# A change to a kernel

A Trainium2 kernel in Tile. Each change is traced through the code before it is run; then its result is given, and at the end why.

## The inputs

From the reference program:

~~~python
D_MODEL = 1024
BATCH = 1
SEQ = 256
DEPTH = 2
HEAD_DIM = 64
N_HEADS = 4
BRANCH_WIDTH = N_HEADS * HEAD_DIM
N_BRANCHES = 4
Q_BLOCK = 128
RMS_EPS = 1e-6
DSW_PATTERNS = ((128, 1), (512, 4), (2048, 16))
MLA_Q_RANK = 192
MLA_KV_RANK = 128
MLA_NOPE_DIM = 64
MLA_ROPE_DIM = 32
MLA_V_DIM = 64
ROPE_THETA = 10000.0
NSA_CMP_BLOCK = 32
NSA_CMP_STRIDE = 16
NSA_CMP_HIDDEN = 128
NSA_SEL_BLOCK = 64
NSA_TOP_N = 16
NSA_WINDOW = 512
NSA_KV_DIM = 64
NSA_FORCE_SCORE = 1e9
N_ALIBI_HEADS = 8
D_IN = sum(w for _, w in IN_SPLITS)
N_MIXERS = 2
N_ATTN_LAYERS = (DEPTH + 1) // 2
N_RWKV_LAYERS = DEPTH // 2
DA_HEADS = 8
DA_HEAD_DIM = D_MODEL // (2 * DA_HEADS)
DA_QBLOCK = 128
RMS_EPS_2 = 1e-5
RW_HEAD = 64
RW_HEADS = D_MODEL // RW_HEAD
RW_DECAY_LORA = max(32, int(round(1.8 * D_MODEL ** 0.5 / 32)) * 32)
RW_AAA_LORA = max(32, int(round(1.8 * D_MODEL ** 0.5 / 32)) * 32)
RW_MV_LORA = max(32, int(round(1.3 * D_MODEL ** 0.5 / 32)) * 32)
RW_GN_EPS = 64e-5
MOE_GROUPS = 4
def setup_inputs(seed=0):
    out = dict(first_inputs(seed))
    for name, value in second_inputs(seed + 1).items():
        if name != "x":
            out[name + "_2"] = value
    return out
def setup_inputs(seed=0):
    import zlib
    import numpy as np
    out = dict(_drawn_inputs(seed))
    spreads = {}
    factors = {'mla_q_norm': 7.563,
     'mla_kv_norm': 4.418,
     'nsa_b1': 8.0,
     'nsa_b2': 6.786,
     'b_merge': 8.0,
     'attn_subln_g_2': 6.259,
     'rw_w1_2': 8.0,
     'rw_w2_2': 8.0,
     'rw_a0_2': 5.66,
     'rw_k_k_2': 8.0,
     'rw_k_a_2': 7.034,
     'rw_lnx_g_2': 22.492,
     'rw_lnx_b_2': 24.318,
     'moe_rg_b_2': 8.0,
     'moe_re_b_2': 8.0}
    for name, (base, spread) in spreads.items():
        noise = np.random.default_rng([zlib.crc32(name.encode()), seed]).standard_normal(out[name].shape)
        drawn = base * np.exp(spread * noise) if base else spread * noise
        out[name] = __import__('jax').numpy.asarray(drawn.astype(out[name].dtype))
    for name, factor in factors.items():
        out[name] = (out[name] * factor).astype(out[name].dtype)
    return out
~~~

## The kernel

This version passes the check below. Parts that the changes do not touch are left out, as marked.

~~~python
import math
from contextlib import ExitStack
import numpy as np
import concourse.bass as bass
import concourse.tile as tile
from concourse import mybir
F32 = mybir.dt.float32
F32R = mybir.dt.float32r
I32 = mybir.dt.int32
AF = mybir.ActivationFunctionType
OP = mybir.AluOpType
AX = mybir.AxisListType
PSUM = bass.MemoryType.PSUM
D = 1024
S = 256
NEG = 1.0e30
SPLITS = (
    ("a_q", 256), ("a_k", 256), ("a_v", 256), ("a_gate", 256),
    ("b_cq", 192), ("b_ckv", 128), ("b_kpe", 32), ("b_gate", 256),
    ("c_q", 256), ("c_kc", 64), ("c_vc", 64), ("c_ks", 64),
    ("c_vs", 64), ("c_kw", 64), ("c_vw", 64), ("c_g", 12),
    ("c_gate", 256),
    ("d_q", 256), ("d_k", 256), ("d_v", 256), ("d_gate", 256),
)
def _kn(w):
    k, n = w.shape
    return w.reshape(k // 128, 128, n).transpose(1, 0, 2)
def _col(v):
    return np.ascontiguousarray(v.reshape(-1, 128).T)
# ... lines 30 to 35 left out
NAMES_A = ["q0", "k0", "v0", "v1", "q1", "k1", "q2", "k2", "v2", "v3", "q3", "k3", *_four("wo")]
NAMES_R = ("lw0", "lw1", *_four("v"), *_four("r"), "lg2", *_four("k"), *_four("wo"))
BASE_A = 2 * len(NAMES1)
BASE_R = BASE_A + len(NAMES_A)
def _block1_layer(inp, l):
# ... lines 41 to 70 left out
    def put(name, a):
        vec[:a.shape[0], V1[name]:V1[name] + a.shape[1]] = a
# ... lines 73 to 81 left out
    put("pos", np.tile(inp["nsa_pos"][l].transpose(2, 0, 1).reshape(64, 64), (2, 1)))
    return ch, vec
NR_A, NR_B, NR_C = 6, (7, 7), (4, 4)
WB, WB_R = 3, 2
C1 = {}
FMB = 7
DBG = None
# ... lines 89 to 94 left out
    def add(name, a):
        nonlocal off
        a = np.ascontiguousarray(a, np.float32).reshape(128, -1)
        C1[name] = (off, a.shape[1])
        blocks.append(a)
        off += a.shape[1]
# ... lines 101 to 130 left out
COLS = ("fng", "ln1_g0", "ln1_b0", "ln2_g0", "ln2_b0", "ln1_g1", "ln1_b1")
ROWS = ("fng", "ln1_g0", "ln1_b0", "ln2_g0", "ln2_b0", "ln1_g1", "ln1_b1", "ln2_g1", "ln2_b1", "lnx_g", "lnx_b")
# ... lines 133 to 150 left out
def _tables3():
    blocks, off = [], 0
    def add(name, a):
        nonlocal off
        a = np.ascontiguousarray(a, np.float32).reshape(128, -1)
        C3[name] = (off, a.shape[1])
        blocks.append(a)
        off += a.shape[1]
    s, t = np.arange(128)[:, None] % 64, np.arange(64)[None, :]
    same = np.arange(128)[:, None] // 64 == np.arange(128)[None] // 64
# ... lines 161 to 166 left out
    add("jt1", np.tile(join(1)[:64].T, (2, 1)))
# ... lines 168 to 176 left out
def _attn_layer(inp):
    w = inp["attn_w_qkv_2"][0]
    wo = inp["attn_w_o_2"][0]
    un = lambda w, j: _kn(w[:, 256 * j:256 * j + 256]).reshape(128, 2048)
    ws = {"q": w[:, :D], "k": w[:, D:2 * D], "v": w[:, 2 * D:]}
    ch = {f"{n}{i}": un(a, i) for n, a in ws.items() for i in range(4)}
    ch |= {f"wo{i}": _kn(wo[256 * i:256 * i + 256]).reshape(128, 2048) for i in range(4)}
    return [ch[n] for n in NAMES_A]
NSTAT = 4
NCH, NLIVE, NFRONT, KAHEAD, NZ = 3, 3, 14, 3, 2
NBIG = 3
C2 = {}
SHIFT = 1024.0
def _tables2():
    blocks, off = [], 0
    def add(name, a):
        nonlocal off
        a = np.ascontiguousarray(a, np.float32).reshape(128, -1)
        C2[name] = (off, a.shape[1])
        blocks.append(a)
        off += a.shape[1]
# ... lines 198 to 204 left out
    add("bonc", np.tile(bon, 4)[:, None])
    add("natc", np.tile(31.0 - np.arange(32), 4)[:, None])
# ... lines 207 to 212 left out
def layout(inp):
# ... lines 214 to 226 left out
    vec2[:, 0:8] = _col(np.tile(inp["attn_subln_g_2"][0], 8))
# ... lines 228 to 256 left out
class K:
    def __init__(self, ctx, tc, A):
        self.tc, self.nc, self.A = tc, tc.nc, A
        nc = self.nc
        pool = lambda name, bufs, **k: ctx.enter_context(tc.tile_pool(name=name, bufs=bufs, **k))
        self.cst = pool("cst", 1)
        self.ring = pool("ring", NR_A)
# ... lines 264 to 268 left out
        self.nhalf = self.cst.tile([128, 16], F32, name="nhalf")
        nc.vector.memset(self.nhalf, -0.5)
    def dbg(self, name, ap):
        if DBG is None:
            return
        shape = list(ap.shape)
        d = self.nc.dram_tensor("dbg_" + name, shape, F32, kind="ExternalOutput").ap()
        DBG.append("dbg_" + name)
        self.nc.sync.dma_start(d, ap)
    def tab(self, name):
        o, n = C1[name]
        return self.tabt[:, o:o + n]
    def pst(self, shape, dtype, name, tag, bufs=None):
        tag = self.pstags.get(tag, tag)
        return self.ps.tile(shape, dtype, name=name, tag=tag, bufs=self.psbufs[tag])
    def use_psum(self, pool, bufs, tags={}):
        self.ps, self.psbufs, self.pstags = pool, bufs, tags
    def mm_ps(self, tag="mm"):
        return self.pst([128, 2, 256], F32, name="mm", tag=tag)
    def row(self, pool, name, tag="row", c=slice(0, D)):
        n = c.stop - c.start
        t = pool.tile([128, n], F32, name="row", tag=tag, bufs={"u": 1}.get(tag[0], 2))
        i = ROWS.index(name)
        self.nc.sync.dma_start(t, self.A["rows"][i:i + 1, c].to_broadcast([128, n]))
        return t
    def col(self, name):
        i = 96 + 8 * COLS.index(name)
        return self.vec2[:, i:i + 8]
    def ln_stats(self, pool, u, n):
        nc = self.nc
        V = nc.vector
        st = pool.tile([128, 2, D // n, 6], F32, name="lnst", tag="lnst")
        def stats(i, ts=(0, 1)):
            for t in ts:
                h, c = divmod(n * i, 512)
                V.bn_stats(st[:, t, i, :], u[t][h][:, c:c + n])
        def end(x, final=None, late=False):
            mv = pool.tile([128, 2, 2], F32, name="lnmv", tag="lnmv")
            nb = pool.tile([128, 2], F32, name="lnnb", tag="lnnb")
            r = pool.tile([128, 2], F32, name="lnr", tag="lnr")
# ... lines 309 to 340 left out
    def skip(self, acc, x, start):
        for t in range(2):
            for h in range(2):
                self.nc.tensor.matmul(acc[t][h], self.alpha, x[:, t, 512 * h:512 * h + 512], start=start, stop=False,
                                      skip_group_check=True)
    def turn(self, x, out, tag):
        nc = self.nc
        for k2 in range(4):
            ps = self.mm_ps(tag)
            for j in range(2):
                for t in range(2):
                    f = 128 * (2 * k2 + j)
                    nc.tensor.transpose(ps[:, j, 128 * t:128 * t + 128], x[:, t, f:f + 128], self.ident)
            for j in range(2):
                self.rescale(out(2 * k2 + j), ps[:, j], 2 * k2 + j, j)
    def rescale(self, out, src, kk, vector):
        nc = self.nc
        if self.aff is None:
            (nc.vector.tensor_copy if vector else nc.scalar.copy)(out, src)
            return
        g, b = (self.col(n)[:, kk:kk + 1] for n in self.aff)
        if vector:
            nc.vector.tensor_scalar(out, src, g, b, op0=OP.mult, op1=OP.add)
        else:
            nc.scalar.activation(out, src, AF.Identity, scale=g, bias=b)
    def affine(self, x, rows, engine):
        if self.aff is None:
            return
        g, b = rows(self.aff)
        for t in range(2):
            engine.tensor_mul(x[:, t], x[:, t], g)
            engine.tensor_add(x[:, t], x[:, t], b)
    def load(self, i):
        w = self.ring.tile([128, 2048], F32, name="w", tag="w")
        self.nc.sync.dma_start(w, self.A["wd"][i])
        return w
    def split(self, pool, src, n, tag, bufs, shape=None):
        nc = self.nc
        hi = pool.tile([128, n], F32R, name=tag + "h", tag=tag + "h", bufs=bufs)
        lo = pool.tile([128, n], F32R, name=tag + "l", tag=tag + "l", bufs=bufs)
        v = (lambda a: a) if shape is None else (lambda a: a.rearrange("p (k n) -> p k n", k=shape))
        nc.scalar.copy(v(hi), src)
        nc.vector.tensor_sub(v(lo), src, v(hi.bitcast(F32)))
        return hi, lo
    def parts_w(self, pool, w):
        return [lambda h=h: self.split(pool, w[:, 1024 * h:1024 * h + 1024], 1024, "w", self.wb) for h in range(2)]
# ... lines 387 to 389 left out
        def reach(p):
            while len(order) <= p and len(start) < len(names):
                n, mk = seq[len(start)]
                start[n] = len(order)
                order.extend(mk())
        def part(p):
            reach(p + self.wb - 1)
            for i in range(p, min(p + self.wb, len(order))):
                if i not in made:
                    made[i] = order[i]()
            return made[p]
        def unit(name):
            i = names.index(name)
            while name not in start:
                reach(len(order))
            p = start[name]
            reach(len(order))
            n = (start[names[i + 1]] if i + 1 < len(names) else len(order)) - p
            return (part(p + q) for q in range(n))
        return unit
    def mm3(self, out, st, mv, start, stop):
        nc = self.nc
        (sh, sl), (mh, ml) = st, mv
        nc.tensor.matmul(out, sh, mh, start=start, stop=False, skip_group_check=True)
        nc.tensor.matmul(out, sh, ml, start=False, stop=False, skip_group_check=True)
        nc.tensor.matmul(out, sl, mh, start=False, stop=stop, skip_group_check=True)
    def fm(self, ps, w, hT):
        hh, hl = hT
        for i, (wh, wl) in enumerate(w):
            wh, wl = (a.rearrange("p (k n) -> p k n", n=256) for a in (wh, wl))
            for j in range(2):
                c = slice(128 * j, 128 * j + 128)
                for kk in range(4):
                    k = 4 * i + kk
                    self.mm3(ps[:, j, :], (wh[:, kk, c], wl[:, kk, c]), (hh[:, k, :], hl[:, k, :]),
                             k == 0 and j == 0, k == 7)
    def tm(self, ps, w, hT):
        hh, hl = hT
        for i, (wh, wl) in enumerate(w):
            wh, wl = (a.rearrange("p (k n) -> p k n", n=256) for a in (wh, wl))
            for t in range(2):
                c = slice(128 * t, 128 * t + 128)
                for kk in range(4):
                    k = 4 * i + kk
                    self.mm3(ps[:, t, :], (hh[:, k, c], hl[:, k, c]), (wh[:, kk, :], wl[:, kk, :]),
                             k == 0 and t == 0, k == 7)
    def rstd(self, pool, ss, n, eps, cnt):
        nc = self.nc
        v = pool.tile([128, 16], F32, name="rsv", tag="rsv", bufs=4)
        r = pool.tile([128, 16], F32, name="rsr", tag="rsr", bufs=4)
        nc.vector.tensor_scalar(v[:, :cnt], ss, 1.0 / n, eps, op0=OP.mult, op1=OP.add)
        nc.gpsimd.tensor_tensor(r[:, :cnt], v[:, :cnt], self.nhalf[:, :cnt], op=OP.pow)
        return r[:, :cnt]
    def sumsq(self, junk, x, out):
        self.nc.scalar.activation(junk, x, AF.Square, accum_out=out)
    def split_T(self, pool, src, g, name, bufs=1):
        nc = self.nc
        hi = pool.tile([128, 8, 256], F32R, name=name + "h", tag=name + "h", bufs=bufs)
        lo = pool.tile([128, 8, 256], F32R, name=name + "l", tag=name + "l", bufs=bufs)
# ... lines 449 to 465 left out
def softmax_unit(k, pool, sp, strip, gate, norm=True):
    nc = k.nc
    sb = pool.tile([128, 384], F32, name="sb", tag="sb", bufs=3)
    st = pool.tile([128, 8], F32, name="sst", tag="sst", bufs=4)
# ... lines 470 to 484 left out
def transpose_p(k, pool, p, bufs=2):
    nc = k.nc
    ps = k.pst([128, 512], F32, name="ptp", tag="t")
    nc.tensor.transpose(ps[:, 0:128], p[:, 256:384], k.ident)
    nc.tensor.transpose(ps[:, 128:256], p[:, 0:128], k.ident)
    nc.tensor.transpose(ps[:, 256:384], p[:, 128:256], k.ident)
    pt = pool.tile([128, 384], F32, name="pt", tag="pt", bufs=bufs)
    nc.scalar.copy(pt, ps[:, :384])
    return pt
def scores(k, qT, kT):
    nc = k.nc
    sp = k.pst([128, 384], F32, name="sp", tag="s")
    nc.tensor.matmul(sp[:, 0:256], qT[:, 128:256], kT, start=True, stop=True)
    nc.tensor.matmul(sp[:, 256:384], qT[:, 0:128], kT[:, 0:128], start=True, stop=True)
    return sp
def pv(k, o, v0, v1, pt, start=True, stop=True):
    nc = k.nc
    nc.tensor.matmul(o, v0, pt[:, 0:256], start=start, stop=False, skip_group_check=not start)
    nc.tensor.matmul(o[:, 128:256], v1, pt[:, 256:384], start=False, stop=stop, skip_group_check=not start)
def block1_layer(k, P, l, x):
    nc, tc = k.nc, k.tc
    if True:
# ... lines 507 to 509 left out
        hbm = P.tile([128, 32], F32, name="hbm")
        nc.vector.tensor_scalar(hbm, v("bm", 32), 0.5, None, op0=OP.mult)
        ss = P.tile([128, 2], F32, name="ss")
        xs = P.tile([128, 2, D], F32, name="xs", tag="xs")
# ... lines 514 to 522 left out
        def mg(i, j):
            def make():
                if j == 0:
                    brs[i] = ld(f"br{i}")
                m = k.parts_w(P, ld(f"mg{i}{j}"))
                b = brs[i].rearrange("p (k n) -> p k n", k=2)[:, :, 256 * j:256 * j + 256]
                return m + [lambda: k.split(P, b, 512, "b", 2, 2)]
            return f"mg{i}{j}", make
# ... lines 531 to 538 left out
        def fm_unit(c, name, scale=None):
            ps = k.mm_ps()
            k.fm(ps, unit(c), hT)
            o = P.tile([128, 2, 256], F32, name=name, tag="fm", bufs=FMB)
            if scale is None:
                nc.scalar.copy(o, ps)
            else:
                nc.scalar.activation(o, ps, AF.Copy, scale=scale)
            return o
        def tm_unit(c):
            ps = k.mm_ps()
            k.tm(ps, unit(c), hT)
            return ps
# ... lines 552 to 554 left out
        bst = P.tile([128, 8], F32, name="bst")
        gc = P.tile([128, 2, 12], F32, name="gc")
        kpr = P.tile([128, 2, 32], F32, name="kpr")
        rc = tb("ropec").rearrange("p (t e) -> p t e", t=2)
        rs = tb("ropes").rearrange("p (t e) -> p t e", t=2)
        cqn = P.tile([128, 2, 192], F32, name="cqn")
# ... lines 561 to 567 left out
        kp2 = P.tile([128, 2, 32], F32, name="kp2")
# ... lines 569 to 574 left out
        cv = P.tile([128, 2, 128], F32, name="cv")
        nc.scalar.copy(cv, t2[:, :, 0:128])
        ckvn = P.tile([128, 2, 128], F32, name="ckvn")
# ... lines 578 to 583 left out
        av = P.tile([128, 2, 256], F32, name="av", tag="fm", bufs=FMB)
        nc.scalar.copy(av, avp)
        ys = {}
        def attend(i, o_ps):
            o = P.tile([128, 2, 256], F32, name=f"o{i}", tag="oy", bufs=2)
            nc.vector.tensor_copy(o, o_ps)
            ys[i] = o
            k.dbg(f"o{l}{i}", o)
        def o_tile():
            return k.pst([128, 2, 256], F32, name="o", tag="o")
        yT = {}
        mg = P.tile([128, 8, 256], F32, name="mg", tag="xs")
        def gate(i):
            ps = k.mm_ps()
            k.fm(ps, unit("g" + "abcd"[i]), hT)
            sg = P.tile([128, 2, 256], F32, name="sg", tag="g", bufs=3)
# ... lines 600 to 603 left out
            yh = P.tile([128, 2, 256], F32R, name=f"yh{i}", tag="yh", bufs=3)
            yl = P.tile([128, 2, 256], F32R, name=f"yl{i}", tag="yl", bufs=3)
# ... lines 606 to 608 left out
        def merge(i):
            for u4 in range(4):
# ... lines 611 to 620 left out
                tg = P.tile([128, 2, 256], F32, name="tg", tag="g", bufs=3)
# ... lines 622 to 643 left out
        cqT = P.tile([128, 2, 256], F32, name="cqT", tag="fm", bufs=FMB)
# ... lines 645 to 650 left out
        ckT = P.tile([128, 256], F32, name="ckT")
        nc.vector.tensor_scalar(ckT, cT[:, 0, :], v("kvn", 1), None, op0=OP.mult)
        bk = [P.tile([128, 2, 256], F32, name=f"bk{i}", tag="fm", bufs=FMB) for i in range(2)]
# ... lines 654 to 656 left out
        qs = P.tile([128, 2, 4, 96], F32, name="qs")
        q2 = P.tile([128, 4, 32], F32, name="q2")
# ... lines 659 to 672 left out
        bq = [P.tile([128, 2, 256], F32, name=f"bq{i}", tag="fm", bufs=FMB) for i in range(2)]
# ... lines 674 to 688 left out
        bv = P.tile([128, 2, 256], F32, name="bv", tag="fm", bufs=FMB)
# ... lines 690 to 703 left out
        cks = P.tile([128, 2, 256], F32, name="cks", tag="fm", bufs=FMB)
# ... lines 705 to 709 left out
        crh = P.tile([128, 2, 16, 15], F32, name="crh", tag="fm", bufs=FMB)
# ... lines 711 to 722 left out
        u = P.tile([128, 2, 16], F32, name="cu")
        u3 = P.tile([128, 2, 16], F32, name="cu3")
# ... lines 725 to 737 left out
        kcm = P.tile([128, 32], F32, name="kcm")
        vcm = P.tile([128, 4, 32], F32, name="vcm")
# ... lines 740 to 746 left out
        vblk = P.tile([128, 4, 64], F32, name="vblk")
# ... lines 748 to 756 left out
        scb = P.tile([128, 2, 4, 32], F32, name="scb")
        cst = P.tile([128, 2, 8], F32, name="cst")
# ... lines 759 to 777 left out
        cpt = P.tile([128, 256], F32, name="cpt")
# ... lines 779 to 783 left out
        for h in range(4):
            j, b = h // 2, 64 * (h % 2)
            for w in range(2):
                sp = scores(k, cq[b:b + 64, j, :], cks[b:b + 64, w, :])
                gt = P.tile([128, 2], F32, name="gt", bufs=2)
# ... lines 789 to 800 left out
        dv = P.tile([128, 2, 256], F32, name="dv", tag="fm", bufs=FMB)
# ... lines 802 to 804 left out
        for h2 in range(2):
            de = P.tile([128, 2, 384], F32, name="de", tag="de", bufs=2)
# ... lines 807 to 816 left out
            for h in (2 * h2, 2 * h2 + 1):
# ... lines 818 to 829 left out
                at = P.tile([128, 384], F32, name="at", tag="pt", bufs=2)
# ... lines 831 to 839 left out
        mh = P.tile([128, 8, 256], F32R, name="mh", tag="hTh")
        ml = P.tile([128, 8, 256], F32R, name="ml", tag="hTl")
# ... lines 842 to 850 left out
def final_norm(k, P, x):
    nc = k.nc
    ss = P.tile([128, 2], F32, name="fss")
    xs = P.tile([128, D], F32, name="fjunk")
    for t in range(2):
        k.sumsq(xs, x[:, t, :], ss[:, t:t + 1])
    r = k.rstd(P, ss, D, 1e-6, 2)
    nc.scalar.activation(x[:, 0, :], x[:, 0, :], AF.Copy, scale=r[:, 0:1])
    nc.vector.tensor_scalar(x[:, 1, :], x[:, 1, :], r[:, 1:2], None, op0=OP.mult)
    k.aff = "fng"
ALPHA = 4.0 ** 0.25
def attn_layer(k, P, x):
    nc = k.nc
    causal = P.tile([128, 256], F32, name="causal")
    o, n = C1["causal"]
    nc.scalar.dma_start(causal, k.A["tab"][:, o:o + n])
    lam = P.tile([128, 4, 64], F32, name="lam")
    nc.scalar.dma_start(lam, k.A["lam"][0:1, :].to_broadcast([128, 256]).rearrange("p (a b) -> p a b", a=4))
    lj = P.tile([128, 64], F32, name="lj")
    ls = P.tile([128, 4], F32, name="ls")
# ... lines 871 to 877 left out
    sub = P.tile([128, 8], F32, name="sub")
# ... lines 879 to 885 left out
    ojunk = P.tile([128, 128], F32, name="ojunk")
# ... lines 887 to 912 left out
    for i in range(4):
        ps = k.mm_ps()
        k.fm(ps, unit(f"q{i}"), xT)
        q = P.tile([128, 2, 256], F32, name="q", tag="fm", bufs=6)
# ... lines 917 to 919 left out
        kk = P.tile([128, 2, 256], F32, name="kk", tag="fm", bufs=6)
        nc.scalar.copy(kk, ps)
        if i % 2 == 0:
            for h in range(2):
                ps = k.mm_ps()
                k.tm(ps, unit(f"v{i + h}"), xT)
                v = P.tile([128, 2, 256], F32, name="v", tag="v", bufs=3)
# ... lines 927 to 929 left out
        o = P.tile([128, 2, 256], F32, name="os", tag="os", bufs=4)
        oss = P.tile([128, 2, 2], F32, name="oss", tag="oss", bufs=4)
# ... lines 932 to 955 left out
    oT = [P.tile([128, 8, 256], F32R, name="oT", tag="xT" + n) for n in "hl"]
# ... lines 957 to 960 left out
def plan():
    big = list(range(NSTAT, NSTAT + NBIG))
    mid = list(range(NSTAT + NBIG, 32))
    groups = [[(r, 64) for r in range(NSTAT)]]
    while big or mid:
        if big and len(groups) % 2:
            groups.append([(mid.pop(0), 64), (mid.pop(0), 64), (big.pop(0), 128)])
        else:
            groups.append([(mid.pop(0), 64) for _ in range(min(4, len(mid)) - (len(mid) == 5))])
    return groups
class Moe:
    def __init__(self, k, P, l, x):
        self.k, self.P, self.l, self.x = k, P, l, x
        self.nload = 0
        self.rings = [(k.ring2, "w2", NR_B[l]), (k.ring, "w", NR_A), (P, "w3", NR_C[l])]
        self.w = {}
    def slot(self):
        n = self.nload % sum(r[2] for r in self.rings)
        self.nload += 1
        for pool, tag, bufs in self.rings:
            if n < bufs:
                return pool.tile([128, 2048], F32, name="w", tag=tag, bufs=bufs)
            n -= bufs
    def unit(self, src):
        w = self.slot()
        self.k.nc.sync.dma_start(w, src)
        return w
    def rows(self, names):
        w, out = self.slot(), []
        for i, n in enumerate(names):
            j = ROWS.index(n)
            out.append(w[:, D * i:D * i + D])
            self.k.nc.sync.dma_start(out[-1], self.k.A["rows"][j:j + 1].to_broadcast([128, D]))
        return out
    def load(self, r, e):
        we = self.k.A["we"]
        if isinstance(e, int):
            self.w[r] = [self.unit(we[self.l, e, j]) for j in range(6)]
        else:
            self.w[r] = [self.unit(we[self.l, bass.ds(e, 1), j].rearrange("o p n -> (o p) n")) for j in range(6)]
    def tab(self, name):
        o, n = C2[name]
        return self.t2[:, o:o + n]
    def route(self):
# ... lines 1005 to 1009 left out
        ones = self.ones = P.tile([128, 128], F32, name="ones")
        nc.gpsimd.memset(ones, 1.0)
        one_r, before = (P.tile([128, 128], F32R, name=n) for n in ("oner", "bef"))
        nc.gpsimd.tensor_copy(one_r, ones)
        nc.gpsimd.tensor_copy(before, tb("before"))
        xT = P.tile([128, 8, 256], F32, name="xT", tag="xg", bufs=2)
# ... lines 1016 to 1023 left out
        lT = P.tile([128, 512], F32, name="lT", tag="a")[:, 0:256]
# ... lines 1025 to 1028 left out
        V = nc.vector
        sm = lambda name, *sh: P.tile([128, *sh], F32, name=name)
        bc = lambda a, n: a[:, :, None].to_broadcast([128, 2, n])
        wb = lambda name, n: tb(name)[:, None, :].to_broadcast([128, 2, n])
        def first(dst, e, mx, n, wname, tmp, tmx):
            V.tensor_tensor(tmp, e, bc(mx, n), op=OP.is_equal)
            V.tensor_mul(tmp, tmp, wb(wname, n))
            V.tensor_reduce(tmx, tmp, axis=AX.X, op=OP.max)
            V.tensor_tensor(dst, tmp, bc(tmx, n), op=OP.is_equal)
# ... lines 1038 to 1072 left out
        M, G = P.tile([128, 2, 4, 8], F32R, name="M"), sm("G", 2, 4, 8)
# ... lines 1074 to 1095 left out
    def route2(self):
# ... lines 1097 to 1102 left out
        q = P.tile([32, 2, 32], F32, name="rkt")
        c = P.tile([32, 1], F32, name="rkc")
        V.scalar_tensor_tensor(q[:, 0], self.cnt[0:32, 0:32], 32.0, tb("bonr")[0:32], op0=OP.mult, op1=OP.add)
        V.scalar_tensor_tensor(c, self.cnt[0:32, 32:33], 32.0, tb("bonc")[0:32], op0=OP.mult, op1=OP.add)
        self.pgT = P.tile([128, 2, 256], F32, name="pgT")
        V.tensor_copy(self.pgT[0:32], ptp[0:32])
        self.pm = P.tile([32, 32], F32, name="pm")
        R, self.ordi = self.rank(q[:, 0], c, q[:, 1], self.pm, "s")
        self.posR, self.GR = R[:, 0:2], R[:, 2:4]
    def rank(self, row, col, tmp, pm, n):
        k, P, nc = self.k, self.P, self.k.nc
        V, tb = nc.vector, self.tab
        c = P.tile([32, 1], F32, name="rko" + n)
# ... lines 1116 to 1120 left out
        oi = P.tile([32, 32], I32, name="oi" + n)
# ... lines 1122 to 1126 left out
        R = P.tile([128, 4, 32], F32, name="pR" + n)
        V.tensor_copy(R, rp)
        return R, oi
    def excess(self):
        k, P, nc = self.k, self.P, self.k.nc
        V, tb = nc.vector, self.tab
        t = P.tile([32, 32], F32, name="ext")
        self.exc = P.tile([32, 2], F32, name="exc")
# ... lines 1135 to 1140 left out
        self.mxi = P.tile([128, 1], I32, name="mxi")
        V.tensor_copy(self.mxi, ps[:, 0:1])
    def onehot(self, C, pos, dst):
        for t in range(2):
            self.k.nc.vector.tensor_scalar(dst[:, t], self.tab("slot")[:, 0:C], pos[:, t], None, op0=OP.is_equal)
    def slots(self, C, pos, G):
        k, P, nc = self.k, self.P, self.k.nc
        o = P.tile([128, 2, 128], F32, name="o2", tag="o2")
# ... lines 1149 to 1156 left out
        oT = P.tile([128, 256], F32R, name="ohT", tag="ohT", bufs=2)
        nc.scalar.copy(oT, ps[:, 0:256])
        gs = P.tile([128, 1], F32, name="gs", tag="gs", bufs=3)
# ... lines 1160 to 1174 left out
    def xg_tile(self):
        return self.P.tile([128, 8, 256], F32, name="xg", tag="xg", bufs=2)
    def expert(self, C, xg, w, fill, before=lambda: None):
        k, P, nc = self.k, self.P, self.k.nc
        V = nc.vector
        n = 128 // C
        W = 512 // n
# ... lines 1182 to 1195 left out
        a = P.tile([128, 512], F32, name="a", tag="a", bufs=1)[:, 0:W]
# ... lines 1197 to 1203 left out
        aT = P.tile([128, 512], F32, name="aT", tag="aT", bufs=1)
# ... lines 1205 to 1220 left out
    def scaled(self, y, gs):
        k, P, nc = self.k, self.P, self.k.nc
        out = []
        for p in y:
            yh = P.tile([128, 512], F32R, name="yh", tag="yh", bufs=1)
            yl = P.tile([128, 512], F32R, name="yl", tag="yl", bufs=1)
            nc.scalar.activation(yh, p, AF.Copy, scale=gs)
            nc.vector.scalar_tensor_tensor(yl, p, gs, yh.bitcast(F32), op0=OP.mult, op1=OP.subtract)
            out.append((yh, yl))
        return out
    def combine(self, oT, ys, first, last):
        nc = self.k.nc
        for u in range(2):
            (yh, yl), r = (ys[u], slice(0, 128)) if len(ys) == 2 else (ys[0], slice(64 * u, 64 * u + 64))
            for t in range(2):
                o = self.acc[t][u]
                tt = oT[r, 128 * t:128 * t + 128]
                nc.tensor.matmul(o, tt, yh[r], start=first, stop=False, skip_group_check=True)
                nc.tensor.matmul(o, tt, yl[r], start=False, stop=last, skip_group_check=True)
    def overflow(self):
        k, P, nc = self.k, self.P, self.k.nc
        V, tb = nc.vector, self.tab
        key, row = (P.tile([32, n], F32, name="ov" + str(n)) for n in (1, 64))
        V.scalar_tensor_tensor(key, self.exc[:, 0:1], 32.0, tb("natc")[0:32], op0=OP.mult, op1=OP.add)
        ps = k.pst([128, 32], F32, name="ovr", tag="mm")
        nc.tensor.matmul(ps[0:32], key.to_broadcast([32, 32]), k.ident[0:32, 0:32], start=True, stop=True)
        V.tensor_copy(row[:, 0:32], ps[0:32])
        pm = P.tile([32, 32], F32, name="ovp")
        R, oi = self.rank(row[:, 0:32], key, row[:, 32:64], pm, "o")
        cp = k.pst([128, 32], F32, name="ovc", tag="mm")
        nc.tensor.matmul(cp, self.exc[:, 1:2].to_broadcast([32, 128]), pm, start=True, stop=True)
        pos = P.tile([128, 2, 32], F32, name="ovs")
        V.tensor_sub(pos, R[:, 0:2], cp[:, None, :].to_broadcast([128, 2, 32]))
        for r in range(7):
            e = nc.values_load(oi[0:1, r:r + 1], engines=[mybir.EngineType.SP], min_val=0, max_val=31,
                               skip_runtime_bounds_check_because="an order of 32 experts holds 0 to 31")
            self.load("o", e)
            for part in range(2 if r < 2 else 1):
                if part:
                    V.tensor_scalar(pos[:, :, r], pos[:, :, r], -128.0, None, op0=OP.add)
                oh = P.tile([128, 2, 256], F32R, name="oh", tag="oh", bufs=2)[:, :, 0:128]
                self.onehot(128, pos[:, :, r:r + 1], oh)
                oT, gs = self.slots(128, pos[:, :, r:r + 1], R[:, 2:4, r:r + 1])
                xg = self.xg_tile()
                for _ in self.gather(xg, oh, 128):
                    pass
                y = self.expert(128, xg[:, :, 0:128], self.w["o"], lambda i: None)
                self.combine(oT, self.scaled(y, gs), False, True)
    def run(self, out=None):
        k, P, x, nc, l = self.k, self.P, self.x, self.k.nc, self.l
        for r in range(NSTAT):
            self.load(r, r)
        self.xh = P.tile([128, 2, D], F32R, name="xh")
        self.xl = P.tile([128, 2, D], F32R, name="xl")
        self.route()
        self.acc = [[k.pst([128, 512], F32, name=f"acc{t}{u}", tag=f"acc{t}{u}") for u in range(2)] for t in range(2)]
        groups = plan()
        got = {}
        def prep(i):
            oh = P.tile([128, 2, 256], F32R, name="oh", tag="oh", bufs=2)
            xg = self.xg_tile()
            w = 0
            for r, C in groups[i]:
                pos = self.posm if r < NSTAT else self.posR
                self.onehot(C, pos[:, :, r:r + 1], oh[:, :, w:w + C])
                got[r] = xg[:, :, w:w + C]
                w += C
            yield from self.gather(xg, oh, w)
        pre = prep(0)
        next(pre)
        self.route2()
        seq = [(i, r, C) for i, g in enumerate(groups) for r, C in g]
        metas, pend = {}, []
        def meta(n):
            if n < len(seq) and seq[n][1] in got:
                r = seq[n][1]
                pos = self.posm if r < NSTAT else self.posR
                metas[n] = self.slots(seq[n][2], pos[:, :, r:r + 1], (self.Gf if r < NSTAT else self.GR)[:, :, r:r + 1])
        meta(0)
        nxt = iter(())
        with k.tc.manual_schedule(engines={mybir.EngineType.PE}):
            for n, (i, r, C) in enumerate(seq):
                if r >= NSTAT:
                    e = nc.values_load(self.ordi[0:1, r:r + 1], engines=[mybir.EngineType.SP], min_val=0, max_val=31,
                                       skip_runtime_bounds_check_because="an order of 32 experts holds 0 to 31")
                    self.load(r, e)
                if n == 20:
                    k.affine(x, self.rows, nc.gpsimd)
                first, last = r == groups[i][0][0], r == groups[i][-1][0]
                if first and i + 1 < len(groups):
                    nxt = prep(i + 1)
                def fill(j):
                    if j == 0:
                        while pend:
                            pend.pop(0)()
                        for _ in range(1 if len(groups[i]) == 4 else 2):
                            next(nxt, None)
                        if n == 4:
                            self.excess()
                    else:
                        if last:
                            for _ in nxt:
                                pass
                            if i + 2 == len(groups):
                                pend.append(lambda: k.skip(self.acc, x, False))
                        meta(n + 1)
                y = self.expert(C, got[r], self.w[r], fill, lambda: next(pre, None))
                oT, gs = metas[n]
                ys = self.scaled(y, gs)
                pend.append(lambda oT=oT, ys=ys, n=n: self.combine(oT, ys, n == 0, n == len(seq) - 1))
            pend.pop()()
        others, self.rings = self.rings, self.rings[1:2]
        if out is not None:
            g, b = self.rows((f"ln2_g{l}", f"ln2_b{l}"))
        self.rings = others[::2]
        mxv = nc.values_load(self.mxi[0:1, 0:1], min_val=0, max_val=512,
                             skip_runtime_bounds_check_because="there are 512 assignments")
        with k.tc.If(mxv > 0):
            self.overflow()
        stats, end = k.ln_stats(P, self.acc, 512)
        end(x, out and (g, b, out), True)
        k.aff = f"ln2_g{l}", f"ln2_b{l}"
def weave(tile, ks, finish, out, kTs, oT, make):
    now, live, done = 0.0, [], set()
    n = dict(t=0, k=0, f=0, o=0)
    def start(rank, kind, f):
        live.append([rank, kind, n[kind], f(n[kind]), now, 0])
        n[kind] += 1
    while n["o"] < 4 or live:
        kinds = [g[1] for g in live]
        if n["k"] < 4 and "k" not in kinds and 2 * n["k"] - KAHEAD < n["t"]:
            start(100 + n["k"], "k", ks)
        if n["t"] < 8 and n["t"] // 2 in kTs and kinds.count("t") < NLIVE and \
                all(g[5] >= NFRONT for g in live if g[1] == "t"):
            start(10 * n["t"], "t", tile)
        if len(kTs) == 4 and not oT:
            oT.extend(make(i) for i in "hl")
        if oT and n["f"] < 4 and "f" not in kinds and {("t", 2 * n["f"]), ("t", 2 * n["f"] + 1)} <= done:
            start(20 * n["f"] + 15, "f", finish)
        if n["o"] < 4 and "o" not in kinds and n["t"] == 8 and ("f", n["o"]) in done and \
                all(g[2] == 7 and g[5] >= NFRONT for g in live if g[1] == "t"):
            start(90 + n["o"], "o", out)
        ready = [g for g in live if g[4] <= now]
        g = min(ready, key=lambda g: g[0]) if ready else min(live, key=lambda g: (g[4], g[0]))
        now = max(now, g[4])
        try:
            pe, wait = next(g[3])
            now += pe + 0.1
            g[4], g[5] = now + wait, g[5] + 1
        except StopIteration:
            live.remove(g)
            done.add((g[1], g[2]))
def rwkv_layer(k, P, x, then):
    nc = k.nc
    chain = ExitStack()
    Q = chain.enter_context(k.tc.tile_pool(name="chain", bufs=1, reuse_waits="tile"))
    V, T, ACT, G = nc.vector, nc.tensor, nc.scalar, nc.gpsimd
    t3 = P.tile([128, k.A["tab3"].shape[1]], F32, name="t3")
    nc.sync.dma_start(t3, k.A["tab3"])
    def tb(name):
        o, n = C3[name]
        return t3[:, o:o + n]
    vec = k.vec2
    v2 = lambda name, j, i=0: vec[:, V2[name] + 8 * i + j:V2[name] + 8 * i + j + 1]
    hw0 = P.tile([128, 16], F32, name="hw0")
    V.tensor_scalar(hw0, vec[:, V2["w0"]:V2["w0"] + 16], 0.5, None, op0=OP.mult)
    ld = lambda n: k.load(BASE_R + NAMES_R.index(n))
    unit = k.units([(n, lambda n=n: k.parts_w(P, ld(n))) for n in NAMES_R if n[0] != "l"])
    xT = [Q.tile([128, 2, 256], F32, name=f"xT{h}", tag="Gr" if h < NCH else "BK", bufs=NCH) for h in range(4)]
    k.turn(x, lambda kk: xT[kk // 2][:, kk % 2], "f")
    k.affine(x, lambda names: [k.row(P, n, tag="uv" + i) for n, i in zip(names, "01")], G)
    xx = P.tile([128, 8, 256], F32, name="xx", tag="xx")
    for h in range(4):
        q = slice(2 * h, 2 * h + 2)
        V.tensor_scalar(xx[:, q, 0:1], xT[h][:, :, 0:1], -1.0, None, op0=OP.mult)
        (G if h == 2 else V).tensor_sub(xx[:, q, 1:256], xT[h][:, :, 0:255], xT[h][:, :, 1:256])
    def mix(i, out_tag):
        m = P.tile([128, 8, 256], F32, name="mix", tag=out_tag)
        for kk in range(8):
            V.scalar_tensor_tensor(m[:, kk, :], xx[:, kk, :], v2("mu", kk, i), xT[kk // 2][:, kk % 2, :], op0=OP.mult, op1=OP.add)
        return m
    def mix_split(i, swap=False):
        hi = P.tile([128, 8, 256], F32R, name="mh", tag="hTh")
        lo = P.tile([128, 8, 256], F32R, name="ml", tag="hTl")
        for kk in range(8):
            m = P.tile([128, 256], F32, name="mx", tag="mx", bufs=2)
            V.scalar_tensor_tensor(m, xx[:, kk, :], v2("mu", kk, i), xT[kk // 2][:, kk % 2, :], op0=OP.mult, op1=OP.add)
            if swap:
                d = lambda a: a[:, kk, :].rearrange("p (t e n) -> p t e n", t=2, e=2)
                s4 = m.rearrange("p (t e n) -> p t e n", t=2, e=2)
                for e in range(2):
                    ACT.copy(d(hi)[:, :, 1 - e, :], s4[:, :, e, :])
                    V.tensor_sub(d(lo)[:, :, 1 - e, :], s4[:, :, e, :], d(hi)[:, :, 1 - e, :].bitcast(F32))
            else:
                ACT.copy(hi[:, kk, :], m)
                V.tensor_sub(lo[:, kk, :], m, hi[:, kk, :].bitcast(F32))
        return hi, lo
    lw, lw1 = ld("lw0"), ld("lw1")
    xw, xa = mix(3, "hTh"), mix(4, "hTl")
    hp = k.pst([128, 256], F32, name="hp", tag="f")
    for kk in range(8):
        T.matmul(hp[0:64], lw[:, 64 * kk:64 * kk + 64], xw[:, kk, :], start=(kk == 0), stop=(kk == 7))
        T.matmul(hp[64:128], lw[:, 512 + 64 * kk:576 + 64 * kk], xa[:, kk, :], start=(kk == 0), stop=(kk == 7))
    hid = P.tile([128, 2, 256], F32, name="hid")
    G.memset(hid, 0.0)
    ACT.activation(hid[0:64, 0], hp[0:64], AF.Tanh)
    V.tensor_copy(hid[64:128, 1], hp[64:128])
    wa2 = lw[:, 1024:2048]
    xg = mix(5, "hTh")
    gp = k.mm_ps("f")
    for kk in range(8):
        o = 160 * kk
        T.matmul(gp[:, 0, :], lw1[:, o:o + 128], xg[:, kk, :], start=(kk == 0), stop=(kk == 7))
# ... lines 1434 to 1436 left out
    gh = P.tile([128, 2, 256], F32, name="gh")
# ... lines 1438 to 1441 left out
    UV = [P.tile([128, D], F32, name=f"uv{c}") for c in range(4)]
# ... lines 1443 to 1451 left out
    rT = P.tile([128, 8, 256], F32, name="rT", tag="rT")
# ... lines 1453 to 1459 left out
    ysw = P.tile([128, 2, D], F32, name="ysw", tag="xx")
    srk = P.tile([128, 2, 16], F32, name="srk")
    Tt = lambda n, sh, bufs=1: Q.tile(sh, F32, name=n, tag=n, bufs=bufs)
    q4 = lambda a: a.rearrange("p (t e n) -> p t e n", t=2, e=2)
    b4 = lambda a: a.rearrange("p t (b n) -> p t b n", b=4)
    def tile(j):
        zt = f"z{j % NZ}"
        K = kTs[j // 2][:, j % 2, :]
# ... lines 1468 to 1526 left out
        at = Tt("lw_", [128, 256])
# ... lines 1528 to 1532 left out
        AT = Tt("AT", [128, 2, 128])
        ACT.copy(AT, tp[:, 0:256].rearrange("p (t n) -> p t n", t=2))
        yield 0.4, 0.0
        BK = Tt("BK", [128, 4, 128], NCH)
# ... lines 1537 to 1547 left out
        AD = Tt("AD", [128, 4, 128], 2)
# ... lines 1549 to 1597 left out
        ZT = Tt("ZT", [128, 4, 64], NCH)
# ... lines 1599 to 1611 left out
        S = None
        for c in range(4):
# ... lines 1614 to 1629 left out
            if c < 3:
                T.matmul(sp, BK[:, c, :], UV[c][:, f], start=False, stop=True, skip_group_check=True)
                Sn = Q.tile([128, 128], F32, name="S", tag="S", bufs=4)
                G.memset(Sn, 0.0)
                for h in range(2):
# ... lines 1635 to 1638 left out
                    else:
                        sd = Q.tile([128, 64], F32, name="sd", tag="sd", bufs=2)
                        G.tensor_scalar(sd[hs], S[hs, hs], dl, None, op0=OP.mult)
                        V.scalar_tensor_tensor(Sn[hs, hs], sp[hs, hs], dl, sd[hs], op0=OP.mult, op1=OP.add)
                S = Sn
                yield 1.0, 0.9
    def finish(u4):
        c = slice(256 * u4, 256 * u4 + 256)
        y = ysw[:, :, c].rearrange("p t (h n) -> p t h n", h=4)
        st = P.tile([128, 3, 8], F32, name="gst", tag="gst", bufs=2)
        s3 = lambda i: st[:, i].rearrange("p (t h) -> p t h", t=2)
        tmp = P.tile([128, 2, 4, 64], F32, name="gtmp", tag="gtmp")
# ... lines 1651 to 1677 left out
        for jj in range(2):
# ... lines 1679 to 1687 left out
            m = P.tile([128, 256], F32, name="mx", tag="mx", bufs=2)
# ... lines 1689 to 1694 left out
    def ks(u4):
# ... lines 1696 to 1703 left out
                    q = 4 * i + kk
                    k.mm3(ps[:, j, :], (wh[:, kk, c], wl[:, kk, c]), (hh[:, q, :], hl[:, q, :]), q == 0 and j == 0, q == 7)
                    if kk % 2 == 1:
                        yield 0.65, 0.0
        kT = P.tile([128, 2, 256], F32, name="kT", tag="kT", bufs=2)
        ACT.copy(kT, ps)
        kTs[u4] = kT
    acc = []
    def out(u4):
        if not acc:
            acc.extend([k.pst([128, 512], F32, name="acc", tag="f" if t else "z0") for h in range(2)] for t in range(2))
            k.skip(acc, x, True)
        w = list(unit(f"wo{u4}"))
        for i, t, h in [(i, t, h) for i in range(2) for t in range(2) for h in range(2)] if u4 < 3 else \
                [(i, t, h) for t in range(2) for h in range(2) for i in range(2)]:
            kk, c, f = 2 * u4 + i, slice(128 * t, 128 * t + 128), slice(512 * h, 512 * h + 512)
            k.mm3(acc[t][h], (oT[0][:, kk, c], oT[1][:, kk, c]), (w[i][0][:, f], w[i][1][:, f]), False, kk == 7)
            yield 0.65, 0.0
    oT = []
    weave(tile, ks, finish, out, kTs, oT, lambda i: P.tile([128, 8, 256], F32R, name="oT" + i, tag="hT" + i))
    chain.close()
    then()
    stats, end = k.ln_stats(P, acc, 512)
    end(x, late=True)
    k.aff = "ln1_g1", "ln1_b1"
PS_R = {"mm": 1, "f": 2, "u": 1, "z0": 2, "z1": 2}
PS_A = {"mm": 3, "t": 2, "s": 2, "o": 1}
PS_M = {"mm": 4, "acc00": 1, "acc01": 1, "acc10": 1, "acc11": 1}
def program(tc, A, out, start="l0", stop="out"):
    with ExitStack() as ctx:
        k = K(ctx, tc, A)
        nc = k.nc
        x = k.res.tile([128, 2, D], F32, name="x", tag="x")
        nc.sync.dma_start(x, A["x"])
        order = ["l0", "l1", "fin", "attn", "moe0", "rwkv", "moe1"]
        run = order[order.index(start):]
        if stop in order:
            run = run[:run.index(stop) + 1]
        idn = k.cst.tile([128, 128], F32, name="idn")
        nc.scalar.dma_start(idn, A["tab"][:, 0:128])
        k.ident = idn
        k.alpha = k.cst.tile([128, 128], F32, name="alpha")
        nc.gpsimd.tensor_scalar(k.alpha, idn, ALPHA, None, op0=OP.mult)
        if "moe0" in run or "moe1" in run:
            k.t2 = k.cst.tile([128, A["tab2"].shape[1]], F32, name="t2")
            nc.scalar.dma_start(k.t2, A["tab2"])
            k.rw = k.cst.tile([128, 578], F32, name="rw")
            nc.scalar.dma_start(k.rw, A["rw"])
        k.vec2 = k.cst.tile([128, A["vec2"].shape[1]], F32, name="vec2")
        nc.scalar.dma_start(k.vec2, A["vec2"])
        with tc.tile_pool(name="psA", bufs=1, space=PSUM, reuse_waits="tile") as ps:
            k.use_psum(ps, PS_A)
            if "l0" in run or "l1" in run:
                with tc.tile_pool(name="b1c", bufs=1) as c1, tc.tile_pool(name="b1", bufs=1) as P:
                    k.tabt = c1.tile([128, A["tab"].shape[1]], F32, name="tab")
                    nc.sync.dma_start(k.tabt, A["tab"])
                    k.vec1 = c1.tile([128, 2 * NV1], F32, name="vec1")
                    nc.sync.dma_start(k.vec1, A["vec1"])
                    for l in range(2):
                        if f"l{l}" in run:
                            block1_layer(k, P, l, x)
            if "fin" in run:
                with tc.tile_pool(name="fin", bufs=1) as P:
                    final_norm(k, P, x)
            ring2 = ctx.enter_context(ExitStack())
            def open_ring2():
                k.ring2 = ring2.enter_context(tc.tile_pool(name="ring2", bufs=1, side="right", reuse_waits="tile"))
            if "attn" in run:
                open_ring2()
                with tc.tile_pool(name="attn", bufs=1, reuse_waits="tile") as P:
                    attn_layer(k, P, x)
            elif "moe0" in run:
                open_ring2()
        for l in range(2):
            if l == 1 and "rwkv" in run:
                with tc.tile_pool(name="psR", bufs=1, space=PSUM, reuse_waits="tile") as ps, tc.tile_pool(name="rwkv", bufs=1, reuse_waits="tile") as P:
                    k.use_psum(ps, PS_R, {"t": "mm"})
                    k.wb = WB_R
                    rwkv_layer(k, P, x, open_ring2 if "moe1" in run else lambda: None)
            elif l == 1 and "moe1" in run:
                open_ring2()
            if f"moe{l}" in run:
                with tc.tile_pool(name=f"psM{l}", bufs=1, space=PSUM, reuse_waits="tile") as ps, tc.tile_pool(name=f"moe{l}", bufs=1, reuse_waits="tile") as P:
                    k.use_psum(ps, PS_M, {"t": "mm"})
                    Moe(k, P, l, x).run(out if l == 1 and stop == "out" else None)
                ring2.close()
        if stop != "out":
            with tc.tile_pool(name="end", bufs=1) as P:
                k.affine(x, lambda names: [k.row(P, n) for n in names], nc.vector)
            nc.sync.dma_start(out, x)
def kernel(**inputs):
    import concourse.bacc as bacc
    from concourse.bass_utils import run_bass_kernel_spmd
    arrays = layout(inputs)
    nc = bacc.Bacc("TRN2", target_bir_lowering=False, num_devices=1)
    aps = {n: nc.dram_tensor("in_" + n, a.shape, mybir.dt.from_np(a.dtype), kind="ExternalInput").ap()
           for n, a in arrays.items()}
    out = nc.dram_tensor("out", (S, D), F32, kind="ExternalOutput").ap()
    with tile.TileContext(nc) as tc:
        program(tc, aps, out.rearrange("(t p) d -> p t d", t=2))
    r = run_bass_kernel_spmd(nc, [{"in_" + n: a for n, a in arrays.items()}], core_ids=[0])
    return r.results[0]["out"].reshape(1, S, D)
~~~

## The check

Each version is built for the chip and then run in the instruction-level simulator with its race detector on. The run must end, and the outputs must be finite and agree with the reference within bounds. A version can fail by a data race, a semaphore race, a deadlock, NaN or inf, wrong values, a read of memory that it has not written, or a refusal by the build. The simulator fills memory that was never written with NaN and refuses most reads of bytes that still belong to an earlier tile. Tile gives a tile its slot at its first write; tiles of one tag take their slots in the order in which the code first writes them, while other ready work may be reordered; a deadlock over slots is found when the kernel is built. The race detector takes semaphore waits and drains, with what follows from them, as order. Queue order serves between TensorE's matmuls and transposes, except in the row-tile case below; on another engine it does not order a compute instruction's write after an earlier compute instruction's read, whatever the distance. It also counts as data races, when nothing orders them, two engines on one PSUM bank and 32-partition quadrant, reads included; two matmuls from different row tiles of one tiling mode into one bank and quadrant; and two Pool instructions in which different Q7 cores both read or both write the same 16 partitions, the cores being counted from each operand's start partition. A wait on an engine's compute instruction covers its earlier compute instructions. Most reads of SBUF or PSUM bytes last written under another tensor's name are refused, padding included.

## Change 1, to the kernel above

~~~diff
--- before.py
+++ after.py
@@ -1329,10 +1329,10 @@
                 ys = self.scaled(y, gs)
                 pend.append(lambda oT=oT, ys=ys, n=n: self.combine(oT, ys, n == 0, n == len(seq) - 1))
             pend.pop()()
-        others, self.rings = self.rings, self.rings[1:2]
+        last, self.rings = self.rings[1:2], self.rings[::2]
         if out is not None:
             g, b = self.rows((f"ln2_g{l}", f"ln2_b{l}"))
-        self.rings = others[::2]
+        self.rings = last
         mxv = nc.values_load(self.mxi[0:1, 0:1], min_val=0, max_val=512,
                              skip_runtime_bounds_check_because="there are 512 assignments")
         with k.tc.If(mxv > 0):
@@ -1799,7 +1799,7 @@
     aps = {n: nc.dram_tensor("in_" + n, a.shape, mybir.dt.from_np(a.dtype), kind="ExternalInput").ap()
            for n, a in arrays.items()}
     out = nc.dram_tensor("out", (S, D), F32, kind="ExternalOutput").ap()
-    with tile.TileContext(nc) as tc:
+    with tile.TileContext(nc, schedule_with_timeline_sim=True) as tc:
         program(tc, aps, out.rearrange("(t p) d -> p t d", t=2))
     r = run_bass_kernel_spmd(nc, [{"in_" + n: a for n, a in arrays.items()}], core_ids=[0])
     return r.results[0]["out"].reshape(1, S, D)
~~~

### Trace

1. Hunk 1, in `Moe.run`, alters the ring lists after the expert loop. `last` becomes `self.rings[1:2]`, which is `(k.ring, "w", 6)`. `self.rings` becomes `[::2]`, which is `(k.ring2, "w2", 7)` and `(P, "w3", 4)`. The rows tile now comes from those two, and afterwards `self.rings = last`, so `overflow` loads through tag `w`. Hunk 2 adds `schedule_with_timeline_sim=True` to `TileContext`. No shape, PSUM bank or hand-written semaphore changes.

2. Does rebinding `last` disturb a closure? `fill` reads `if last:`, and `last` was set by `first, last = r == groups[i][0][0], ...`. `fill` is passed only to `self.expert(C, got[r], self.w[r], fill, ...)` within its trip. The appended lambdas bind `oT`, `ys` and `n` as defaults, or call `k.skip(self.acc, x, False)`. `combine` has its own parameter named `last`. The final `pend.pop()()` runs before the rebind, so nothing printed reads the new value except `self.rings = last`.

3. Are the right slices taken? The tuple assignment evaluates both right sides on the full three-entry list, so `last` is one entry and `self.rings` two. Both stay lists of triples, as `slot` and its `sum(r[2] ...)` need.

4. Where do the rows land? `rows` takes one slot of [128, 2048] and fills columns 0:1024 and 1024:2048 with `g` and `b`. This happens only with `out` given, that is for l = 1. The printed loads are 32 × 6 = 192, and the affine at n == 20 adds one if `aff` is set. Taking 193, 193 % 11 = 6, below 7, so the tile is a `w2` one. Another count from unseen lines would give `w2` or `w3`, both with the same tile shape. Older tiles there hold expert weights, whose readers are all emitted before this point; the slot comes free when they finish.

5. Does the rows tile live long enough? It is read in `end(x, out and (g, b, out), True)`, after `overflow`. `ring2.close()` and the closing of `P` come after `run` returns, so the read is inside the pool's life. Between write and read no further `w2` or `w3` tile is requested, because `overflow` now sees only `w`. Holding the slot across the `If` therefore starves nothing.

6. Can `overflow` run with six slots instead of eleven? Trip r = 0: `self.load("o", e)` makes six units, n = nload % 6 is always below 6, so all six are `w` tiles and fill the ring exactly. `expert` runs twice on `self.w["o"]` (r < 2). Trip r = 1 asks for six more: the first waits for unit 0 of trip 0, and so on. Their last readers are the second part of trip 0, emitted earlier and needing none of the new units. Trips 2 to 6 run one part each by the same rule. Only one expert's weights are needed at once, so six is enough and no cycle forms. Had `rows` also held a `w` slot, a trip would have had five; it does not.

7. Could `w` be held by something else on entry? The main loop's `w` tiles have all their readers before the `If`, and the affine rows at n == 20 are read there by `k.affine`. None survives to block `overflow`. For l = 0 no rows tile is taken, so all six serve.

8. What follows for l = 0? `rwkv_layer` loads through `k.ring` with the same tag and six buffers. Those tiles are first written after the conditional's in code order, so they wait for its releases; the prefetch gets later, but the data are unaffected. `ring2` and `P` have less work inside the `If` before they close, which removes reuse hazards rather than adding any.

9. Does any capacity grow? Tags `w`, `w2` and `w3` keep their tile size and counts, so space is unchanged.

10. Hunk 2: can a different timing model break order? Semaphores come from tracked accesses, and first writes per tag keep code order. PE within the expert loop stays under `manual_schedule`. The flag's effect in the builder is not visible in the printed code, and the Trainium skill does not say; a slot deadlock under another order is the residual risk.

11. No fault was found. The riskiest new access is the seven-trip reload of six `w` slots inside the `If`; it is closed by `self.load("o", e)` preceding both uses and by the rows tile lying in `w2` or `w3`. The forecast is a pass, with remaining doubt on the scheduling flag.

Verdict before the run: it passes the check (chance of passing: 83 in 100).

### Result

The version passed the check.

## Why change 1 passed

A near version deadlocked:

~~~text
DeadlockException: Deadlock detected!
Tile w_18467 (needed by I-18437, BassTileConditionalBlock from kernel.py::1337) is waiting for a slot of tag 'w' (without tag= or offset=, a tile's tag is its name) of pool 'ring' (bufs=6); only 1 of that tag's slots is held (by w_18427), but this control-flow block can't start until as many are free as its body uses.
If the tiles on a line above must be live at the same time, raise bufs= for their tag or give some of them another tag.
  line 1801, in kernel: with tile.TileContext(nc, schedule_with_timeline_sim=True) as tc:
~~~

From that version to this one:

~~~diff
--- before.py
+++ after.py
@@ -1330,7 +1330,8 @@
                 pend.append(lambda oT=oT, ys=ys, n=n: self.combine(oT, ys, n == 0, n == len(seq) - 1))
             pend.pop()()
-        self.rings = self.rings[1:2]
+        last, self.rings = self.rings[1:2], self.rings[::2]
         if out is not None:
             g, b = self.rows((f"ln2_g{l}", f"ln2_b{l}"))
+        self.rings = last
         mxv = nc.values_load(self.mxi[0:1, 0:1], min_val=0, max_val=512,
                              skip_runtime_bounds_check_because="there are 512 assignments")
~~~

The easiest place to break is the tile from `rows`: it is written before `with k.tc.If(mxv > 0)` and read after it, in `end(x, out and (g, b, out), True)`. `overflow` sits between them and calls `self.load("o", e)`, which asks for six slots of `w` when the ring list holds only `(k.ring, "w", NR_A)`, and `NR_A` is 6.

In the near version `self.rings = self.rings[1:2]` stood before `rows`, so that tile took a `w` slot as well. The message says one slot of `w` was held, by w_18427, and that the block "can't start until as many are free as its body uses". The holder is likely the tile of `g` and `b`: its release needs `end`, and `end` comes after the block, so neither could move.

Here `self.rings[::2]` is in force while `rows` runs, and `self.rings = last` follows. The tile lands in `w2` or `w3`, which the overflow loads never request, and all six `w` slots come free once the expert loop's readers finish. The kernel before the change kept the same separation the other way round: rows in `w`, overflow in `others[::2]`. The deciding rule comes from the message. The near build has the same `schedule_with_timeline_sim=True`, so the flag alone does not explain the deadlock.

On a chip. No chip run of this version is shown, and a pass in the simulator leaves that open.

The trace in hindsight. The forecast was right. Step 6 decided it, with steps 4 and 5: six units fill six slots, and the rows tile lies under another tag. The recount agrees: 32 × 6 = 192 loads, plus one for the affine gives 193, and 193 % 11 = 6, under 7, hence `w2`. Step 6 argued trip by trip; the builder's rule, that the whole block waits for all the slots its body uses, shows only in the message, and the placement satisfies that too. Step 10 left the scheduling flag open as something the printed code does not show; the pass settles it for this build. Step 4 allowed for a different count from unseen lines and covered both outcomes.

To carry over. When a change moves tiles between slot rings around a `tc.If`, count the slots of each tag that the block's body uses, and check that tiles which the body does not use, but which are read after the block, leave as many free.
